# A change to a kernel

A Trainium2 kernel in raw Bass. Each change is traced through the code before it is run; then its result is given, and at the end why.

## The inputs

From the reference program:

~~~python
D_MODEL = 1024
BATCH = 1
SEQ = 256
DEPTH = 2
CHUNK = 64
N_MEM = 256
D_MIX = D_MODEL
D_GLA = D_MIX // 2
D_SGU = D_MIX - D_GLA
GLA_HEADS = 4
D_QK = D_GLA // 2
GLA_DK = D_QK // GLA_HEADS
GLA_DV = D_GLA // GLA_HEADS
GATE_RANK = 16
GATE_TEMP = 16.0
SGU_GROUPS = 4
SGU_BLOCK = 128
SGU_CH = D_SGU // SGU_GROUPS
XATTN_HEADS = 4
XATTN_DH = D_MODEL // XATTN_HEADS
N_EXPERTS = 16
N_EXPERT_GROUPS = 4
EXPERTS_PER_GROUP = N_EXPERTS // N_EXPERT_GROUPS
TOP_K = 2
D_EXPERT = D_MODEL // 2
DN_ALPHA = (2.0 * DEPTH) ** 0.25
DN_BETA = (8.0 * DEPTH) ** -0.25
LN_EPS = 1e-5
RMS_EPS = 1e-6
D_IN = 2 * D_QK + 2 * D_GLA + GATE_RANK + 2 * D_SGU
N_EVEN = (DEPTH + 1) // 2
N_ODD = DEPTH // 2
HEAD_DIM = 64
NEG = -1e30
BIG = 1e30
NORM_EPS = 1e-6
N_BUCKETS = 32
MAX_DISTANCE = 1024
N_BIAS_HEADS = 8
NSA_HEADS = 8
NSA_KV_HEADS = 2
NSA_GROUP = NSA_HEADS // NSA_KV_HEADS
CMP_LEN = 32
CMP_STRIDE = 16
CMP_HIDDEN = 256
SLC_BLOCK = 64
SLC_TOPN = 16
NSA_WINDOW = 512
NSA_QBLOCK = 128
def setup_inputs(seed=0):
    out = dict(first_inputs(seed))
    for name, value in second_inputs(seed + 1).items():
        if name != "x":
            out[name + "_2"] = value
    return out
def setup_inputs(seed=0):
    import zlib
    import numpy as np
    out = dict(_drawn_inputs(seed))
    spreads = {}
    factors = {'final_norm_2': 2.877,
     'norm_mix_2': 3.256,
     'nsa_pos_k_2': 8.0,
     'mla_q_norm_2': 6.135,
     'mla_kv_norm_2': 6.065,
     'swa_sinks_2': 8.0}
    for name, (base, spread) in spreads.items():
        noise = np.random.default_rng([zlib.crc32(name.encode()), seed]).standard_normal(out[name].shape)
        drawn = base * np.exp(spread * noise) if base else spread * noise
        out[name] = jnp.asarray(drawn.astype(out[name].dtype))
    for name, factor in factors.items():
        out[name] = (out[name] * factor).astype(out[name].dtype)
    return out
~~~

## The kernel

This version passes the check below. Parts that the changes do not touch are left out, as marked.

~~~python
from contextlib import ExitStack
import numpy as np
import concourse.bass as bass
from concourse import mybir
F32 = mybir.dt.float32
F32R = mybir.dt.float32r
I32 = mybir.dt.int32
ALU = mybir.AluOpType
ACT = mybir.ActivationFunctionType
AX = mybir.AxisListType
P = 128
S = 256
NT = S // P
D = 1024
# ... lines 15 to 24 left out
HID = 512
HC = HID // P
# ... lines 27 to 33 left out
PIECE = 4096
HALF = PIECE // 2
HI_RING = 4
NBANK = 8
CAP = P // 2
# ... lines 39 to 44 left out
ADA_COLS = 6 * D // P
ADA_EACH = 1
ADA_LOADS = ADA_COLS // ADA_EACH
ADA_FRONT = 8
ADA_LATE = 5
ADA_PLAN = [{"key": 2, "gate": 4, "mixed": 2, "out": 4, "query": 8, "xo": 4},
            {"key": 3, "gate": 7, "mixed": 1, "out": 4, "query": 5, "xo": 4}]
ADA_EARLY = [2 * (plan["key"] + plan["gate"] + plan["mixed"]) for plan in ADA_PLAN]
# ... lines 53 to 56 left out
NPIECES = 2 * (NLIN1 + NMOE) + NLIN_EVEN + NMOE + NLIN_ODD + NMOE
MOE_FIRST = {"0": NLIN1, "1": 2 * NLIN1 + NMOE, "e": 2 * NLIN1 + 2 * NMOE + NLIN_EVEN,
# ... lines 59 to 62 left out
TAGS = ("0", "1", "e", "o")
MOE_LAYER = {tag: n for n, tag in enumerate(TAGS)}
LINEAR = {"0": FIRST_LAYER, "1": FIRST_LAYER, "e": EVEN_LAYER, "o": ODD_LAYER}
# ... lines 66 to 77 left out
ROUNDS = {tag: rounds_of(tag) for tag in TAGS}
SETS = {tag: sets_of(tag) for tag in TAGS}
SET_OF = {tag: {r: (j, s) for j, of in enumerate(SETS[tag]) for s, r in enumerate(of)} for tag in TAGS}
MOE_PIECES = {tag: [(what, r, h) for what, r in round_order(len(ROUNDS[tag])) for h in range(len(ROUNDS[tag][r]))]
              for tag in TAGS}
WHAT = {"g": 0, "u": 1, "d": 2}
Y_BASE = {tag: sum(len(ROUNDS[t]) for t in TAGS[:n]) for n, tag in enumerate(TAGS)}
def split_halves():
    halves, parts = [], {}
# ... lines 87 to 93 left out
def ring_plan():
    slot, full, need = [], [], []
    held, landed = [-1] * SLOTS, [0] * SLOTS
    for tag in TAGS:
        first, linear = MOE_FIRST[tag], LINEAR[tag]
# ... lines 99 to 114 left out
    before = SPLIT_HALVES[n - HI_RING] + 1 if n >= HI_RING else 0
# ... lines 116 to 128 left out
PARAM, PARAM_N = layout([
# ... lines 130 to 186 left out
class Banks:
    def __init__(self, full, drained):
        self.full, self.drained = full, drained
        self.count = [0] * NBANK
        self.next = 0
        self.jobs = {}
# ... lines 193 to 196 left out
        self.jobs[name] = (b, self.count[b])
    def wait_full(self, eng, name):
        b, n = self.jobs[name]
        eng.wait_ge(self.full[b], n)
# ... lines 201 to 217 left out
def program(nc, weights, ada, cst, prm, vecs, x_in, xT_in, memT_in, out, scratch):
    ctx = ExitStack()
    with ctx:
        def sb(name, *shape):
            return ctx.enter_context(nc.sbuf_tensor(name, [P, *shape], F32))
        def sem(name):
            return ctx.enter_context(nc.semaphore(name))
# ... lines 225 to 236 left out
        work, work_parts = halves_view("work", 14336)
        mod_rows = sb("mod_rows", 2, D)
        small = sb("small", 736)
        psum = [ctx.enter_context(nc.psum_tensor(f"bank{b}", [P, 512], F32)) for b in range(NBANK)]
        silu_row = sb("silu_row", D)[:, :]
        def cut(t, at, *shape):
            n = int(np.prod(shape))
            ap = t[:, at:at + n]
            if len(shape) == 2:
                return ap.rearrange("p (a b) -> p a b", a=shape[0])
            if len(shape) == 3:
                return ap.rearrange("p (a b c) -> p a b c", a=shape[0], b=shape[1])
            return ap
# ... lines 250 to 259 left out
        GL = 6144
# ... lines 261 to 276 left out
        EX = GL
        esig = cut(work, EX, 2, HID)
        eh = cut(work, EX + 1024, 2, HID)
        ehT = cut(work, EX + 2048, 2, HC, P)
# ... lines 281 to 395 left out
        y_hi_ready = sem("y_hi_ready")
        banks = Banks([sem(f"bank_full{i}") for i in range(NBANK)],
                      [sem(f"bank_drained{i}") for i in range(NBANK)])
# ... lines 399 to 431 left out
        OUTS = [(T, n) for n in range(2) for T in range(NT)]
        def cross_units(tag):
            out = []
            for hp in range(2):
                for T in range(NT):
                    t = slice(T * P, (T + 1) * P)
                    out.append(dict(
# ... lines 439 to 443 left out
                        first=True, last=True, o=f"{tag}.o.{hp}.{T}", regions=4,
                        halves=[o_[:, 4 * hp:4 * hp + 4, t] for o_ in o_parts]))
            return out
        def pair_units(tag, q, branches, chunk0):
            out = []
            for i in range(PAIRS):
                for T in range(NT):
                    t = slice(T * P, (T + 1) * P)
                    for b, (kf, vf, n, g, biases, sink) in enumerate(branches):
                        nk_ = n or (T + 1) * P
                        tiles = 1 if n else T + 1
                        out.append(dict(
# ... lines 456 to 460 left out
                            first=b == 0, last=b == len(branches) - 1, o=f"{tag}.o.{i}.{T}",
                            regions=1, dest=oT[:, chunk0 + i:chunk0 + i + 1, t]))
# ... lines 463 to 488 left out
        def mla_units():
            out = []
            for i in range(2):
                for T in range(NT):
                    t = slice(T * P, (T + 1) * P)
                    n = (T + 1) * P
                    out.append(dict(
# ... lines 496 to 498 left out
                                 (qrT[:, i, t], krz[:, a, 0:n])] for a in range(2)],
                        pv=[(a, a, kt, lv[:, kt, (2 * i + a) * P:(2 * i + a + 1) * P])
                            for a in range(2) for kt in range(T + 1)],
                        first=True, last=True, o=f"mla.o.{i}.{T}", regions=2,
                        dest=oT[:, 2 * i:2 * i + 2, t]))
            return out
        def numbered(units, first):
            for k, u in enumerate(units):
# ... lines 507 to 514 stand in the diff
            return tokens[j % 2][:, c0:c0 + 2, 0:width], t[:, :].rearrange("p (c n) -> p c n", c=2)[:, :, 0:width]
        def picked(tag, j, n):
            return NT * (2 * (5 * MOE_LAYER[tag[0]] + j) + n)
        def gathered_ahead(tag, r):
            of = [j for j, rs in enumerate(SETS[tag[0]]) if j > 1 and rs[0] == r + 2]
            return of[0] if of else None
        def ring_slot(j):
            return ring[:, j, :] if j < RING else \
                hi_plain[:, 2 * (j - RING):2 * (j - RING) + 2, :].rearrange("p a b -> p (a b)")
        class Part:
            def __init__(self, name, h):
                m, n = PARTS[name]
                self.slot, self.full = SLOT[m], FULL[m]
                self.n = n + h + 1
                self.free = hi_free(n + h)
                self.raw = ring[:, self.slot, h * HALF:(h + 1) * HALF]
                self.hi = hi_ring[:, (self.n - 1) % HI_RING, :]
                self.lo = ring_parts[:, self.slot, h * HALF:(h + 1) * HALF]
# ... lines 533 to 538 stand in the diff
        def rest_slot(k):
            return ring_slot(RING + k % 2)
        def rest_full(tag, k):
            return rest_loaded[tag[0]][k % 2], 16 * (k // 2 + 1)
        block = ctx.enter_context(nc.Block())
        @block.tensor
        def _(pe):
            taken = [0]
            release = [0]
            owed = [0]
            def piece():
# ... lines 550 to 552 left out
                release[0] += owed[0]
                owed[0] = 2
                return ring[:, SLOT[m], :]
            def split_piece(name):
# ... lines 557 to 560 left out
                release[0] += owed[0]
                owed[0] = 2
                parts = [Part(name, h) for h in range(2)]
                return [[side(p).rearrange("p (c n) -> p c n", c=DC // 2) for p in parts]
                        for side in (lambda p: p.hi, lambda p: p.lo)]
            def mm(o, lhsT, rhs, start, stop):
                ins = nc.tensor.matmul(o, lhsT, rhs, start=start, stop=stop)
                if release[0] and not stop:
                    ins.then_inc(halves_done, release[0])
                    release[0] = 0
                return ins
            def begin(name):
                if name not in banks.jobs:
                    banks.add(name)
                banks.wait_free(pe, name)
                return psum[banks.jobs[name][0]]
            def end(name, ins):
                ins.then_inc(banks.full[banks.jobs[name][0]], 1)
            def ready(name):
                banks.wait_drained(pe, name)
            def product(name, parts, fresh=None):
                bank = begin(name)
                for n, (c0, c1, rows, pairs) in enumerate(parts):
                    for k, (a, b) in enumerate(pairs):
                        if fresh and n == 0 and k % 6 == 0:
                            ready(f"{fresh}.{k // 6}")
                        ins = mm(bank[0:rows, c0:c1], a, b, k == 0, k == len(pairs) - 1)
                end(name, ins)
            def transposes(name, pairs):
                bank = begin(name)
                for c0, c1, rows, src in pairs:
                    k = src.shape[0]
                    ins = nc.tensor.transpose(bank[0:rows, c0:c1], src, ident[0:k, 0:k])
                end(name, ins)
            def columns(w, n=512):
                return w[:, 0:DC * n].rearrange("p (c n) -> p c n", c=DC)
            def natural(name, T, rhs, src=xT, n=512, at=0):
                product(name, [(at, at + n, P, [(src[:, c, T * P:(T + 1) * P], rhs(c)) for c in range(DC)])])
            def transposed(name, cols, src=xT):
                product(name, [(k * S, (k + 1) * S, f(0).shape[-1] if len(f(0).shape) == 2 else P,
                                [(f(c), src[:, c, :]) for c in range(DC)]) for k, f in enumerate(cols)])
            def moving(w, T, at, n, x_parts=x_parts):
                hi, lo = (lambda c, k=k: w[k][c // 4][:, c % 4, at:at + n] for k in range(2))
                t = slice(T * P, (T + 1) * P)
                return [pair for c in range(DC) for pair in ((x_parts[0][:, c, t], hi(c)), (x_parts[0][:, c, t], lo(c)),
                                                             (x_parts[1][:, c, t], hi(c)))]
            def still(w, m, x_parts=x_parts):
                hi, lo = (lambda c, k=k: w[k][c // 4][:, c % 4, m * P:(m + 1) * P] for k in range(2))
                return [pair for c in range(DC) for pair in ((hi(c), x_parts[0][:, c, :]), (lo(c), x_parts[0][:, c, :]),
                                                             (hi(c), x_parts[1][:, c, :]))]
# ... lines 611 to 619 left out
            def turn(tag, src, norm=None, halves=None):
                for q in range(DC // 2):
                    if norm and q in (0, DC // 4):
                        pe.wait_ge(x_ready, norm) if q else pe.wait_ge(x_half, halves)
                    transposes(f"{tag}.{q}", [(j * S + T * P, j * S + (T + 1) * P, P,
                                               src[:, T, (2 * q + j) * P:(2 * q + j + 1) * P])
# ... lines 626 to 658 left out
            def turn_rows(tag, src, n):
                names = [f"{tag}.{q}" for q in range(DC // 2)]
                into = [begin(name) for name in names]
                for T in range(NT):
                    pe.wait_ge(x_row, NT * n + T + 1)
                    for q, name in enumerate(names):
# ... lines 665 to 670 left out
                        if T == NT - 1:
                            end(name, ins)
                for name in names:
                    ready(name)
            def attention(units, between=None, before_values=None):
                n = len(units)
                for k in range(n + 4):
# ... lines 678 to 682 left out
                    if 3 <= k <= n + 2:
                        u = units[k - 3]
                        pe.wait_ge(att_prob, u["n"] + 1)
                        src = aP(u)
                        transposes(u["name"] + ".t", [
                            ((2 * a + kt) * P, (2 * a + kt + 1) * P, u["kp"], src[:, a, kt * P:kt * P + u["kp"]])
# ... lines 689 to 691 left out
                    if k >= 4:
                        u = units[k - 4]
                        if u["first"]:
                            begin(u["o"])
                        bank = psum[banks.jobs[u["o"]][0]]
                        ready(u["name"] + ".t")
                        src = aPT[:, u["n"] % 2, :, :]
                        for j, (r, a, kt, v) in enumerate(u["pv"]):
                            fresh = u["first"] and (j == 0 or u["pv"][j - 1][0] != r)
                            done = u["last"] and (j == len(u["pv"]) - 1 or u["pv"][j + 1][0] != r)
                            ins = mm(bank[:, r * P:(r + 1) * P], v, src[0:u["kp"], 2 * a + kt, :], fresh, done)
                        if u["last"]:
                            end(u["o"], ins)
            def experts(tag, between=None):
                layer, kinds, sets = MOE_LAYER[tag[0]], ROUNDS[tag[0]], SETS[tag[0]]
                last = len(kinds) - 1
# ... lines 708 to 713 left out
                def gather(j):
                    pe.wait_ge(pick_ready, picked(tag, j, 1))
                    for name, c0, width in gather_jobs(tag, j):
                        product(name, [(c * 2 * P, (c + 1) * 2 * P, P,
                                        [(src[:, T, (c0 + c) * P:(c0 + c + 1) * P],
                                          pick_parts[:, T, 0:width].unsqueeze(1).broadcast_to([P, 2 * P // width, width]))
                                         for src in (src_hi, src_lo(tag)) for T in range(NT)]) for c in range(2)])
# ... lines 721 to 729 left out
                def take(what, r, h):
                    assert MOE_PIECES[tag[0]][taken[0] - MOE_FIRST[tag[0]]] == (what, r, h), (what, r, h)
                    m = taken[0]
                    taken[0] += 1
                    pe.wait_ge(slot_full[SLOT[m]], FULL[m])
                    return ring_slot(SLOT[m])
                def sides(what, r, h, chunks):
                    if len(kinds[r]) == 1:
                        w = take(what, r, h).rearrange("p (c n) -> p c n", c=chunks)
                        return [(range(chunks), slice(0, P), w)]
                    w = take(what, r, h).rearrange("p (a c n) -> p a c n", a=2, c=chunks // 2)
                    return [(range(chunks // 2 * h, chunks // 2 * (h + 1)), slice(CAP * a, CAP * (a + 1)), w[:, a])
                            for a in range(2)]
                def gate_up(what, r, parts=None, fresh={}):
                    name = f"{tag}.{what}{r}"
                    for h in range(len(kinds[r])) if parts is None else parts:
                        o = begin(name) if h == 0 else psum[banks.jobs[name][0]]
                        of = sides(what, r, h, DC)
                        for k, c in enumerate(of[0][0]):
                            if c in fresh:
                                ready(fresh[c])
                            for _, cols, w in of:
                                ins = mm(o[cols, :], tokens_of(tag, r)[:, c, cols], w[:, k, :], c == 0, c == DC - 1)
                        release[0] += 2
                        if c == DC - 1:
                            end(name, ins)
# ... lines 756 to 761 stand in the diff
                    for h in range(len(kinds[r])) if parts is None else parts:
# ... lines 763 to 783 stand in the diff
                gather(0)
                gate(0)
                places(0)
                gate_up("u", 0)
                if between:
                    between()
                gather(1)
                places(1)
                turn_hidden(0)
                down(0)
                gate(1)
                gate_up("u", 1)
                scatter(0)
                for r in range(1, last):
# ... lines 798 to 801 left out
                    if r < last - 1:
                        down(r)
                        if gathered_ahead(tag, r):
                            gather(gathered_ahead(tag, r))
                            places(gathered_ahead(tag, r))
                        gate_up("u", r + 1)
                        scatter(r)
                    else:
                        gate_up("u", r + 1)
# ... lines 811 to 820 stand in the diff
                pe.wait_ge(control_ready, layer + 1)
                over = pe.value_load(control[0:1, layer:layer + 1], min_val=0, max_val=NEXP)
                with pe.If(over > 0):
                    for b in range(NBANK):
                        pe.wait_ge(banks.drained[b], banks.count[b])
                    def single(o, a, b, start, stop):
                        return nc.tensor.matmul(o, a, b, start=start, stop=stop)
                    for e in range(NEXP):
                        for k in range(2):
                            pe.wait_ge(*rest_full(tag, 3 * e + k))
                            w = columns(rest_slot(3 * e + k))
                            for T in range(NT):
                                for c in range(DC):
                                    ins = single(psum[2 * k + T][:, :], xT[:, c, T * P:(T + 1) * P], w[:, c, :], c == 0, c == DC - 1)
                            ins.then_inc(rest_used, 1)
                        pe.wait_ge(rest_hidden, NT * (NEXP * layer + e + 1))
                        for T in range(NT):
                            for c in range(HC):
                                ins = nc.tensor.transpose(psum[T][:, c * P:(c + 1) * P], eh[:, T, c * P:(c + 1) * P], ident)
# ... lines 840 to 842 left out
                        w = rest_slot(3 * e + 2).rearrange("p (c n) -> p c n", c=HC)
                        for k, (T, n) in enumerate(OUTS):
                            for c in range(HC):
                                ins = single(psum[4 + k][:, :], ehT[:, T, c, :], w[:, c, n * 512:(n + 1) * 512],
                                             e == 0 and c == 0, e == NEXP - 1 and c == HC - 1)
# ... lines 848 to 857 left out
            def queries_and_keys(tg):
# ... lines 859 to 861 left out
                q_bank, k_bank = begin(f"{tg}.q"), begin(f"{tg}.k")
                def queries(m, rows):
                    for c in rows:
                        ins = mm(q_bank[:, m * S:(m + 1) * S], w[:, c, m * P:(m + 1) * P], xT[:, c, :], c == 0, c == DC - 1)
                    return ins
                def keys(T, rows):
                    for c in rows:
                        ins = mm(k_bank[:, T * S:(T + 1) * S], xT[:, c, T * P:(T + 1) * P], w[:, c, 256:512], c == 0, c == DC - 1)
# ... lines 870 to 877 left out
                end(f"{tg}.q", queries(1, range(DC)))
                keys(0, range(4, 8))
                ins = keys(1, range(DC))
                end(f"{tg}.k", ins)
            def first_layer(l):
# ... lines 883 to 886 left out
                else:
                    for q in range(DC // 2):
                        ready(f"{l - 1}.turn3.{q}")
# ... lines 890 to 898 left out
                def memory_values(q):
                    w = columns(piece())
                    for T in range(NT):
                        natural(f"{tg}.xv.{T}.{q}", T, lambda c: w[:, c, :], src=memT)
                def memory_keys(q):
                    w = columns(piece())
                    for j in range(2):
                        transposed(f"{tg}.xk.{2 * q + j}",
                                   [lambda c, m=m: w[:, c, m * P:(m + 1) * P] for m in (2 * j, 2 * j + 1)], src=memT)
# ... lines 908 to 1101 left out
        def _(act):
            step = Steps(act, act_steps)
            def fn(o, i, f, **kw):
                return nc.scalar.activation(o, i, f, **kw)
# ... lines 1106 to 1119 left out
            def split(name):
                for h in range(2):
                    part = Part(name, h)
                    act.wait_ge(slot_full[part.slot], part.full)
                    if part.free:
                        act.wait_ge(halves_done, part.free)
                    fn(part.hi, part.raw, ACT.Identity).then_inc(hi_ready, 1)
# ... lines 1127 to 1129 left out
            def turned_high(tag, hi):
                for q in range(DC // 2):
                    banks.wait_full(act, f"{tag}.{q}")
                    fn(hi[:, 2 * q:2 * q + 2, :], psum[banks.jobs[f"{tag}.{q}"][0]][:, :].rearrange("p (a b) -> p a b", a=2),
                       ACT.Identity).then_inc(turn_hi, 1)
            def x_hi(tag, q):
                banks.wait_drained(act, f"{tag}.{q}")
                fn(x_parts[0][:, 2 * q:2 * q + 2, :], xT[:, 2 * q:2 * q + 2, :], ACT.Identity).then_inc(parts_hi, 1)
# ... lines 1138 to 1153 left out
            def attention(units, between=None):
                def exps(u):
                    act.wait_ge(att_max, u["n"] + 1)
                    i = u["n"] % 2
                    b = banks.jobs[u["name"] + ".s"][0]
                    for a in range(2):
                        src = psum[b][:, a * S:a * S + u["nk"]] if u["bias"] is None else aS[:, i, a, 0:u["nk"]]
                        ins = fn(aP(u)[:, a, 0:u["nk"]], src, ACT.Exp, bias=nm[:, i, a:a + 1],
# ... lines 1162 to 1164 left out
                    if u["sink"] is not None:
                        es = sm("es", 2, 2)[:, i, :]
                        ins = fn(es, es, ACT.Exp)
# ... lines 1168 to 1178 left out
                def output_high(u):
                    if "halves" in u:
                        banks.wait_full(act, u["o"])
                        fn(u["halves"][0], psum[banks.jobs[u["o"]][0]][:, :].rearrange("p (a b) -> p a b", a=4), ACT.Identity) \
# ... lines 1183 to 1192 left out
            def src_high(tag, T, ready_row):
                act.wait_ge(x_row, ready_row)
                fn(src_hi[:, T, :], (x if tag[0] in "01" else mix)[:, T, :], ACT.Identity).then_inc(src_split, 1)
            def scaled(T):
                fn(mix[:, T, :], x[:, T, :], ACT.Identity, scale=ALPHA).then_inc(src_split, 1)
# ... lines 1198 to 1214 left out
            def squares(first, rows):
                for n, T in enumerate(rows):
                    act.wait_ge(sum_row, first + n + 1)
                    fn(mix[:, T, :], x[:, T, :], ACT.Square, accum_out=stat_in[:, T:T + 1]).then_inc(squared, 1)
            def experts(tag, between=None):
                layer, kinds, sets = MOE_LAYER[tag[0]], ROUNDS[tag[0]], SETS[tag[0]]
                last = len(kinds) - 1
                def gathered(j):
                    for name, c0, width in gather_jobs(tag, j)[0::2]:
                        to, _ = gathered_part(tag, j, c0, width, psum[0])
                        carry(name, [(to, lambda t: gathered_part(tag, j, c0, width, t)[1])])
                def places(j):
# ... lines 1227 to 1231 left out
                    else:
                        carry(f"{tag}.sg{j}", [(slot_gate[a * CAP:(a + 1) * CAP, home:home + n],
                                                lambda t, a=a: t[a * CAP:(a + 1) * CAP, a:2 * n:2]) for a in range(2)])
                def sig(r):
                    whole(esig[:, r % 2, :], f"{tag}.g{r}", ACT.Silu)
                def hidden(r):
                    whole(ehT[:, r % 2, :, :], f"{tag}.hT{r}")
                def y_hi(r):
# ... lines 1240 to 1246 stand in the diff
                act.wait_ge(rows_out, 128)
                sig(0)
                if between:
                    between()
                gathered(1)
                places(1)
                hidden(0)
                y_hi(0)
                sig(1)
                for r in range(1, last):
                    hidden(r)
                    sig(r + 1)
                    if r == last - 1:
# ... lines 1260 to 1264 left out
                y_hi(last)
                act.wait_ge(control_ready, layer + 1)
                over = act.value_load(control[0:1, layer:layer + 1], min_val=0, max_val=NEXP)
                with act.If(over > 0):
                    def load(k):
                        if k < REST:
                            act.dma_start(rest_slot(k), weights[MOE_FIRST[tag[0]] + k]).then_inc(rest_loaded[tag[0]][k % 2], 16)
                    load(0)
                    load(1)
                    for e in range(NEXP):
                        act.wait_ge(rest_used, REST * layer + 3 * e + 1)
                        load(3 * e + 2)
                        for T in range(NT):
                            fn(esig[:, T, :], psum[T][:, :], ACT.Silu).then_inc(rest_sig, 1)
# ... lines 1279 to 1281 left out
                        for T in range(NT):
                            fn(ehT[:, T, :, :], psum[T][:, :].rearrange("p (c n) -> p c n", c=HC), ACT.Identity).then_inc(rest_hid, 1)
# ... lines 1284 to 1305 left out
            fn(pad_w, pad_w, ACT.Exp).then_inc(pads_fn, 1)
            act.wait_ge(pads_in, 2)
            fn(sm("pads"), sm("pads"), ACT.Ln).then_inc(pads_fn, 1)
            act.wait_ge(c_loaded, 16)
            fn(silu_row, silu_row, ACT.Silu).then_inc(silu_c, 1)
            act.wait_ge(ones_set, 1)
            for l in range(DEPTH):
# ... lines 1313 to 1320 left out
                step(fn(gE, gE, ACT.Exp, scale=-1.0))
                fn(gE, gE, ACT.Ln, bias=1.0).then_inc(gla_log, 1)
# ... lines 1323 to 1357 left out
                fn(rA, rA, ACT.Exp).then_inc(router_exp, 1)
# ... lines 1359 to 1441 left out
        def _(dve):
# ... lines 1443 to 1445 left out
            def drained(name, ins):
                ins.then_inc(banks.drained[banks.jobs[name][0]], 1)
# ... lines 1448 to 1455 left out
            def tt(o, a, b, op):
                return v.tensor_tensor(o, a, b, op)
# ... lines 1458 to 1465 left out
            def split(name):
                for h in range(2):
                    part = Part(name, h)
                    dve.wait_ge(hi_ready, part.n)
                    tt(part.lo, part.raw, part.hi, ALU.subtract).then_inc(lo_ready, 1)
            def x_lo(first):
                for q in range(DC // 2):
                    dve.wait_ge(parts_hi, first + q + 1)
                    two = slice(2 * q, 2 * q + 2)
                    tt(x_parts[1][:, two, :], xT[:, two, :], x_parts[0][:, two, :], ALU.subtract).then_inc(parts_lo, 1)
            def turned(tag, dest=None):
                dest = xT if dest is None else dest
                for q in (1, 3):
                    p_ = bank(f"{tag}.{q}")
                    drained(f"{tag}.{q}", v.tensor_copy(dest[:, 2 * q:2 * q + 2, :],
                                                        p_[:, :].rearrange("p (a b) -> p a b", a=2)))
            turns = [0]
            def turned_low(tag, hi, lo):
                for q in range(DC // 2):
# ... lines 1485 to 1488 left out
                    tt(lo[:, two, :], p_[:, :].rearrange("p (a b) -> p a b", a=2), hi[:, two, :], ALU.subtract) \
                        .then_inc(banks.drained[banks.jobs[f"{tag}.{q}"][0]], 1)
            norms = [0]
            def layer_norm(src):
# ... lines 1493 to 1499 left out
                eps(slice(0, 2), mv_[:, :, 1], 1.0, LN_EPS).then_inc(var_ready, 1)
                vectors_loaded()
                cols = [slice(h * 512, (h + 1) * 512) for h in range(2)]
# ... lines 1503 to 1529 left out
            def residual_rows(tag, l, loads):
                bn, mv_ = sm("bn", 2, 2 * 6), sm("mv", 2, 2)
                cols = [slice(h * 512, (h + 1) * 512) for h in range(2)]
                for T in range(NT):
# ... lines 1534 to 1541 left out
                    eps(slice(T, T + 1), mv_[:, T, 1:2], 1.0, LN_EPS).then_inc(var_ready, 1)
# ... lines 1543 to 1566 left out
            def attention(units, between=None):
# ... lines 1568 to 1600 left out
                def outputs(u):
                    if "halves" in u:
                        outs[0] += 1
                        dve.wait_ge(att_hi, outs[0])
                        hi, lo = u["halves"]
                        drained(u["o"], tt(lo, psum[banks.jobs[u["o"]][0]][:, :].rearrange("p (a b) -> p a b", a=4), hi,
                                           ALU.subtract))
                    elif u["last"]:
                        p_ = bank(u["o"])
                        r = u["regions"]
                        drained(u["o"], v.tensor_copy(u["dest"], p_[:, 0:r * P].rearrange("p (a b) -> p a b", a=r)))
# ... lines 1612 to 1622 left out
            def route(tag, bname, first):
                v.tensor_copy(before_parts, cs("before"))
                v.tensor_copy(ones_parts, cs("ones"))
                src_low(tag)
                if first:
# ... lines 1628 to 1631 left out
                    tt(rA, rA, r2a.unsqueeze(2).broadcast_to([P, 2, 16]), ALU.subtract).then_inc(router_in, 1)
# ... lines 1633 to 1668 left out
            def positions(tag):
# ... lines 1670 to 1681 left out
                for src, dest in ((slot, slot_at(tag)), (gate_of, gate_at(tag))):
                    step(tt(sorted_sums, at.unsqueeze(1).broadcast_to([P, NT, NEXP, NEXP]),
                            src.unsqueeze(2).broadcast_to([P, NT, NEXP, NEXP]), ALU.mult))
                    step(v.tensor_reduce(dest, sorted_sums, AX.X, ALU.add))
            def without_place(tag):
                layer, room = MOE_LAYER[tag[0]], sm("room")
                if tag[0] in SORTED:
                    step(v.tensor_scalar(room, sm("pos"), 2.5, float(CAP), ALU.is_gt, ALU.mult))
                    step(v.tensor_scalar(sm("key"), sm("pos"), 4.5, float(CAP), ALU.is_gt, ALU.mult))
                    step(tt(room, room, sm("key"), ALU.subtract))
                    step(v.tensor_scalar(room, room, float(CAP), None, ALU.add))
                else:
                    step(v.memset(room, float(CAP)))
# ... lines 1695 to 1702 left out
            def src_low(tag):
# ... lines 1704 to 1706 left out
                step(tt(src_lo(tag), plain[:, :, :], src_hi, ALU.subtract))
            def experts(tag, between=None):
                layer, kinds, sets = MOE_LAYER[tag[0]], ROUNDS[tag[0]], SETS[tag[0]]
                total, last = ysum(tag), len(kinds) - 1
                def picks(j):
                    first, n = kinds[sets[j][0]][0], sum(len(kinds[r]) for r in sets[j])
                    rows = P if len(kinds[sets[j][0]]) == 1 else CAP
                    for dest in (pick_parts, pick):
                        for T in range(NT):
                            tt(dest[:, T, 0:n * rows].rearrange("p (s n) -> p s n", s=n),
                               cs("iota")[:, 0:rows].unsqueeze(1).broadcast_to([P, n, rows]),
                               (slot_at(tag) if j else slot)[:, T, first:first + n].unsqueeze(2).broadcast_to([P, n, rows]),
                               ALU.is_equal).then_inc(pick_ready, 1)
                def gathered(j):
                    for name, c0, width in gather_jobs(tag, j)[1::2]:
                        to, got = gathered_part(tag, j, c0, width, bank(name))
                        v.tensor_copy(to, got).then_inc(banks.drained[banks.jobs[name][0]], 1)
                def h(r):
                    banks.wait_drained(dve, f"{tag}.g{r}")
                    p_ = bank(f"{tag}.u{r}")
                    banks.wait_drained(dve, f"{tag}.sg{SET_OF[tag[0]][r][0]}")
                    home = home_of(tag, r)
# ... lines 1729 to 1744 stand in the diff
                        part = total[:, T, n * 512:(n + 1) * 512]
                        tt(part, p_[:, :], part, ALU.add).then_inc(banks.drained[banks.jobs[name][0]], 1)
                picks(0)
                p_ = bank(f"{tag}.count")
                drained(f"{tag}.count", v.tensor_copy(sm("counts"), p_[:, 0:NEXP]))
                gathered(0)
                if tag[0] in SORTED:
                    positions(tag)
# ... lines 1753 to 1761 left out
                y_lo(0)
                h(1)
                picks(2)
                scattered(0)
                for r in range(1, last):
                    if r < last - 1:
                        y_lo(r)
                        if gathered_ahead(tag, r):
                            gathered(gathered_ahead(tag, r))
                    h(r + 1)
                    if r == last - 1:
                        y_lo(r)
# ... lines 1774 to 1784 stand in the diff
                        dve.wait_ge(rest_sig, NT * (NEXP * layer + e + 1))
                        dve.wait_ge(rest_used, REST * layer + 3 * e + 2)
                        for T in range(NT):
                            v.scalar_tensor_tensor(out=eh[:, T, :], in0=psum[2 + T][:, :], scalar=rest[:, T, e:e + 1],
                                                   in1=esig[:, T, :], op0=ALU.mult, op1=ALU.mult).then_inc(rest_hidden, 1)
                    dve.wait_ge(rest_used, REST * (layer + 1))
                    for T, n, name in scatter_names(tag, last):
                        banks.wait_drained(dve, name)
                    for k, (T, n) in enumerate(OUTS):
                        part = total[:, T, n * 512:(n + 1) * 512]
                        ins = tt(part, psum[4 + k][:, :], part, ALU.add)
# ... lines 1796 to 1801 left out
                for T, n, name in scatter_names(tag, last):
# ... lines 1803 to 1813 left out
            def modulation_bias(l):
                assert adas[0] == ADA_COLS * (l + 1), adas[0]
                dve.wait_ge(ada_summed, ADA_COLS * (l + 1))
                cols = sm("modc", 2, ADA_COLS)[:, l, :]
                step(tt(cols, cols, pr("ada_b", 2, ADA_COLS)[:, l, :], ALU.add))
            def sum_squares(cols, parts, junk):
                for k, part in enumerate(parts):
                    step(v.tensor_tensor_reduce(out=junk(k), in0=part, in1=part, scale=1.0, scalar=0.0,
                                                op0=ALU.mult, op1=ALU.add, accum_out=stat_in[:, cols + k:cols + k + 1]))
# ... lines 1823 to 1826 left out
            def squared_rows(first):
                for T in range(NT):
                    dve.wait_ge(squared, first + T + 1)
                    eps(slice(T, T + 1), stat_in[:, T:T + 1], 1.0 / D, RMS_EPS).then_inc(var_ready, 1)
            def adaptive_norm(tag, layer, gain, scale, shift):
                step(gained(layer, gain, scale))
                if tag[0] == "e":
# ... lines 1834 to 1836 left out
                    eps(slice(0, 2), stat_in[:, 0:2], 1.0 / D, RMS_EPS).then_inc(var_ready, 1)
# ... lines 1838 to 1858 left out
            def gated_rows(tag, turn):
                for T in range(NT):
                    for q in range(2):
                        p_ = bank(f"{tag}.{T}.{q}")
                        c = slice(q * 512, (q + 1) * 512)
# ... lines 1864 to 1866 left out
                    eps(slice(T, T + 1), stat_in[:, T:T + 1], 1.0 / D, RMS_EPS).then_inc(var_ready, 1)
                    rstd(1)
                    for q in range(2):
                        c = slice(q * 512, (q + 1) * 512)
# ... lines 1871 to 1899 left out
            tt(pad_w, pad_w, pad_max.unsqueeze(3).broadcast_to([P, 2 * NT, 8, 33]), ALU.subtract).then_inc(pads_in, 1)
# ... lines 1901 to 1908 left out
            for l in range(DEPTH):
# ... lines 1910 to 1922 left out
                tt(gg, gg, gE, ALU.subtract).then_inc(gla_g, 1)
# ... lines 1924 to 1938 left out
                eps(slice(0, 8), mvb[:, :, 1], 1.0, LN_EPS).then_inc(var_ready, 1)
# ... lines 1940 to 1986 left out
                eps(slice(0, 8), stat_in[:, 0:8], 1.0 / P, RMS_EPS).then_inc(var_ready, 1)
# ... lines 1988 to 2005 left out
                if l == 0:
                    v.tensor_copy(onehot_parts[0:33, :], cs("onehot")[0:33, :])
                    step(v.tensor_copy(rel_parts[0:33, 0, :], pr("rel_table")[0:33, :]))
                    tt(rel_parts[0:33, 1, :], pr("rel_table")[0:33, :], rel_parts[0:33, 0, :], ALU.subtract).then_inc(rel_ready, 1)
# ... lines 2010 to 2059 left out
            eps(slice(2, 4), stat_in[:, 2:4], 1.0 / 128, RMS_EPS).then_inc(var_ready, 1)
# ... lines 2061 to 2118 left out
        def _(pool):
# ... lines 2120 to 2126 left out
            def load_row(dest, first):
                pool.dma_start(dest, scratch[8, first * P:first * P + D].partition_broadcast(P)).then_inc(row_loaded, 16)
# ... lines 2129 to 2143 left out
            def load_rows(l, rows):
                for k in rows:
                    early = k < ADA_EARLY[l]
                    last = k - (ADA_FRONT if early else ADA_LATE)
                    if last >= (0 if early else ADA_EARLY[l]):
                        pool.wait_ge(ada_summed, ADA_COLS * l + last + 1)
# ... lines 2150 to 2159 left out
            for l in range(DEPTH):
# ... lines 2161 to 2164 left out
                first, second = ADA_EARLY[l] + 2, ADA_EARLY[l] + 2 * ADA_PLAN[l]["out"] + ADA_LATE
                load_rows(l, range(first))
# ... lines 2167 to 2169 left out
                load_rows(l, range(first, second))
# ... lines 2171 to 2203 left out
        def _(sp):
            def load(m):
                if NEED[m]:
                    sp.wait_ge(halves_done, NEED[m])
                sp.dma_start(ring_slot(SLOT[m]), weights[m]).then_inc(slot_full[SLOT[m]], 16)
            def load_expert(tag, m, found):
                first = MOE_FIRST[tag]
                what, r, h = MOE_PIECES[tag][m - first]
                for p in ROUNDS[tag][r]:
                    if tag in SORTED and p >= 2 and p not in found:
                        k = SORTED.index(tag)
                        sp.wait_ge(order_ready, k + 1)
                        found[p] = sp.value_load(order[0:1, k * NEXP + p:k * NEXP + p + 1], min_val=0, max_val=3 * (NEXP - 1))
# ... lines 2217 to 2223 stand in the diff
                    if p in found:
                        src = weights[bass.ds(found[p] + (first + WHAT[what]), 1), :, cols].rearrange("m p n -> p (m n)")
                    else:
                        src = weights[first + 3 * p + WHAT[what], :, cols]
                    sp.dma_start(dest, src).then_inc(full, 16)
            sp.dma_start(ring[:, 0, 0:HALF], weights[0, :, 0:HALF]).then_inc(first_half, 16)
            sp.dma_start(ring[:, 0, HALF:PIECE], weights[0, :, HALF:PIECE]).then_inc(slot_full[0], 16)
            for tag in TAGS:
                found = {}
                for m in range(MOE_FIRST[tag] - len(LINEAR[tag]), MOE_FIRST[tag]):
                    if m == 1:
                        sp.wait_ge(slot_full[0], 16)
                    if m == 2:
                        sp.wait_ge(setup_loaded, 32)
                    if m:
                        load(m)
                for m in range(MOE_FIRST[tag], MOE_FIRST[tag] + NMOE):
                    load_expert(tag, m, found)
            for T in range(NT):
                sp.wait_ge(out_ready, T + 1)
                sp.dma_start(out[T * P:(T + 1) * P, :], mix[:, T, :]).then_inc(out_stored, 16)
            sp.wait_ge(out_stored, 16 * NT)
def chunks(w):
# ... lines 2247 to 2250 left out
def layouts(a):
    weights = np.zeros((NPIECES, P, PIECE), np.float32)
    at = [0]
    def put(*parts):
        col = 0
        for part in parts:
            weights[at[0], :, col:col + part.shape[1]] = part
            col += part.shape[1]
        at[0] += 1
    def put_cols(w):
        full = np.zeros((D, -(-w.shape[1] // 512) * 512), np.float32)
        full[:, :w.shape[1]] = w
        for q in range(full.shape[1] // 512):
            put(chunks(full[:, q * 512:(q + 1) * 512]))
    def put_experts(g, u, d):
        for k in range(NEXP):
            for w in (g, u, d):
                put(chunks(w[k]))
# ... lines 2269 to 2289 left out
    put(chunks(a["nsa_ck_w1_2"][0]))
    put(chunks(a["nsa_cv_w1_2"][0]))
# ... lines 2292 to 2300 left out
    put(chunks(a["mla_w_q_up_2"][0]), a["mla_w_kv_up_2"][0])
# ... lines 2302 to 2307 left out
    def param(name, v):
        lo, hi = PARAM[name]
# ... lines 2310 to 2361 left out
~~~

## The check

Each version is built for the chip and then run in the instruction-level simulator with its race detector on. The run must end, and the outputs must be finite and agree with the reference within bounds. A version can fail by a data race, a semaphore race, a deadlock, NaN or inf, wrong values, a read of memory that it has not written, or a refusal by the build. The simulator fills memory that was never written with NaN and refuses most reads of bytes that still belong to an earlier tile. The race detector takes semaphore waits and drains, with what follows from them, as order. Queue order serves between TensorE's matmuls and transposes, except in the row-tile case below; on another engine it does not order a compute instruction's write after an earlier compute instruction's read, whatever the distance. It also counts as data races, when nothing orders them, two engines on one PSUM bank and 32-partition quadrant, reads included; two matmuls from different row tiles of one tiling mode into one bank and quadrant; and two Pool instructions in which different Q7 cores both read or both write the same 16 partitions, the cores being counted from each operand's start partition. A wait on an engine's compute instruction covers its earlier compute instructions. Most reads of SBUF or PSUM bytes last written under another tensor's name are refused, padding included.

## Change 1, to the kernel above

~~~diff
--- before.py
+++ after.py
@@ -507,8 +507,8 @@
                 u["n"] = first + k
             return units
         ATT = {"0.x": 0, "1.x": 4, "nsa": 8, "moba": 32, "mla": 40, "swa": 44}
-        def scatter_names(tag, r):
-            return [(T, n, f"{tag}.sc{r}.{T}.{n}") for T, n in OUTS]
+        def scatter_names(tag, r, halves=(0, 1)):
+            return [(T, n, f"{tag}.sc{r}.{T}.{n}") for T, n in OUTS if n in halves]
         def gather_jobs(tag, j):
             return [(f"{tag}.x{j}.{q}", 2 * q, P * len(SETS[tag[0]][j])) for q in range(DC // 2)]
         def gathered_part(tag, j, c0, width, t):
@@ -533,6 +533,10 @@
         YACC = 4096
         def y_parts(tag):
             return cut(work_parts, YACC, D), cut(work_parts, 13312 if tag[0] in "01" else EX + 4992, D)
+        def y_half(tag, r, n):
+            if n == 0 and r == len(ROUNDS[tag[0]]) - 1:
+                return cut(work_parts, 5248, 512), cut(work_parts, EX + 3456, 512)
+            return [y[:, n * 512:(n + 1) * 512] for y in y_parts(tag)]
         def ysum(tag):
             return mix[:, :, :] if tag[0] in "01" else cut(work, 12288, NT, D)
         REST = NEXP * 3
@@ -756,6 +760,16 @@
                 def turn_hidden(r):
                     ready(f"{tag}.u{r}")
                     transposes(f"{tag}.hT{r}", [(j * P, (j + 1) * P, P, eh[:, r % 2, j * P:(j + 1) * P]) for j in range(HC)])
+                def down_columns(n):
+                    ready(f"{tag}.hT{last}")
+                    o = begin(f"{tag}.{last}.{n}.y")
+                    w = take("d", last, n).rearrange("p (a c n) -> p a c n", a=2, c=HC)
+                    for c in range(HC):
+                        for a in range(2):
+                            cols = slice(CAP * a, CAP * (a + 1))
+                            ins = mm(o[cols, :], ehT[:, last % 2, c, cols], w[:, a, c, :], c == 0, c == HC - 1)
+                    end(f"{tag}.{last}.{n}.y", ins)
+                    release[0] += 2
                 def down(r, parts=None):
                     ready(f"{tag}.hT{r}")
                     names = [f"{tag}.{r}.{n}.y" for n in range(2)]
@@ -763,21 +777,19 @@
                         o = [begin(name) if h == 0 else psum[banks.jobs[name][0]] for name in names]
                         of = sides("d", r, h, HC)
                         chunks = list(enumerate(of[0][0]))
-                        final = chunks[-1][1] == HC - 1
-                        for n, (k, c) in ([(n, kc) for n in range(2) for kc in chunks] if final and r == last else
-                                          [(n, kc) for kc in chunks for n in range(2)]):
+                        for n, (k, c) in [(n, kc) for kc in chunks for n in range(2)]:
                             for _, cols, w in of:
                                 ins = mm(o[n][cols, :], ehT[:, r % 2, c, cols], w[:, k, n * 512:(n + 1) * 512],
                                          c == 0, c == HC - 1)
                             if c == HC - 1:
                                 end(names[n], ins)
                         release[0] += 2
-                def scatter(r):
-                    for T, n, name in scatter_names(tag, r):
+                def scatter(r, halves=(0, 1)):
+                    for T, n, name in scatter_names(tag, r, halves):
                         if T == 0:
                             ready(f"{tag}.{r}.{n}.y")
                         product(name, [(0, 512, P, [(place_parts[:, home_of(tag, r), T * P:(T + 1) * P],
-                                                     y[:, n * 512:(n + 1) * 512]) for y in y_parts(tag)])])
+                                                     y) for y in y_half(tag, r, n)])])
                 def gate(r, parts=None):
                     j, s_ = SET_OF[tag[0]][r]
                     gate_up("g", r, parts, {c0: name for name, c0, _ in gather_jobs(tag, j)} if s_ == 0 else {})
@@ -811,10 +823,11 @@
                         down(r, (0,))
                         turn_hidden(r + 1)
                         down(r, (1,))
-                down(last, (0,))
+                down_columns(0)
                 scatter(last - 1)
-                down(last, (1,))
-                scatter(last)
+                scatter(last, (0,))
+                down_columns(1)
+                scatter(last, (1,))
                 assert release[0] == 0
                 assert taken[0] == MOE_FIRST[tag[0]] + NMOE
                 owed[0] = 0
@@ -1240,7 +1253,7 @@
                     for n in range(2):
                         name = f"{tag}.{r}.{n}.y"
                         banks.wait_full(act, name)
-                        fn(y_parts(tag)[0][:, n * 512:(n + 1) * 512], psum[banks.jobs[name][0]][:, :], ACT.Identity) \
+                        fn(y_half(tag, r, n)[0], psum[banks.jobs[name][0]][:, :], ACT.Identity) \
                             .then_inc(y_hi_ready, 1)
                 gathered(0)
                 places(0)
@@ -1729,16 +1742,15 @@
                     v.scalar_tensor_tensor(out=eh[:, r % 2, :], in0=p_[:, :], scalar=slot_gate[:, home:home + 1],
                                            in1=esig[:, r % 2, :], op0=ALU.mult, op1=ALU.mult).then_inc(
                         banks.drained[banks.jobs[f"{tag}.u{r}"][0]], 1)
-                def y_lo(r):
-                    for n in range(2):
+                def y_lo(r, halves=(0, 1)):
+                    for n in halves:
                         name = f"{tag}.{r}.{n}.y"
-                        c = slice(n * 512, (n + 1) * 512)
                         dve.wait_ge(y_hi_ready, 2 * (Y_BASE[tag[0]] + r) + n + 1)
-                        hi, lo = y_parts(tag)
-                        tt(lo[:, c], psum[banks.jobs[name][0]][:, :], hi[:, c], ALU.subtract) \
+                        hi, lo = y_half(tag, r, n)
+                        tt(lo, psum[banks.jobs[name][0]][:, :], hi, ALU.subtract) \
                             .then_inc(banks.drained[banks.jobs[name][0]], 1)
-                def scattered(r):
-                    for T, n, name in scatter_names(tag, r):
+                def scattered(r, halves=(0, 1)):
+                    for T, n, name in scatter_names(tag, r, halves):
                         if r:
                             banks.wait_drained(dve, f"{tag}.sc{r - 1}.{T}.{n}")
                         p_ = bank(name)
@@ -1774,11 +1786,15 @@
                     j, s_ = SET_OF[tag[0]][r + 1]
                     if s_ == 0 and j + 1 < len(sets):
                         picks(j + 1)
-                    scattered(r)
+                    if r < last - 1:
+                        scattered(r)
                 over = dve.value_load(control[0:1, layer:layer + 1], min_val=0, max_val=NEXP)
                 def last_round():
-                    y_lo(last)
-                    scattered(last)
+                    y_lo(last, (0,))
+                    scattered(last - 1)
+                    scattered(last, (0,))
+                    y_lo(last, (1,))
+                    scattered(last, (1,))
                 with dve.If(over > 0):
                     last_round()
                     for e in range(NEXP):
@@ -2217,7 +2233,15 @@
                 if NEED[m]:
                     sp.wait_ge(halves_done, NEED[m])
                 into, full = ring_slot(SLOT[m]), slot_full[SLOT[m]]
+                by_columns = what == "d" and r == len(ROUNDS[tag]) - 1
                 for a, p in enumerate(ROUNDS[tag][r]):
+                    if by_columns:
+                        dest = into[:, a * HALF:(a + 1) * HALF].rearrange("p (c n) -> p c n", c=HC)
+                        e = bass.ds(found[p] + (first + WHAT[what]), 1) if p in found else \
+                            slice(first + 3 * p + WHAT[what], first + 3 * p + WHAT[what] + 1)
+                        src = weights[e, :, :].rearrange("m p (c n) -> p (m c) n", c=HC)[:, :, h * 512:(h + 1) * 512]
+                        sp.dma_start(dest, src).then_inc(full, 16)
+                        continue
                     one = len(ROUNDS[tag][r]) == 1
                     dest = into if one else into[:, a * HALF:(a + 1) * HALF]
                     cols = slice(0, PIECE) if one else slice(h * HALF, (h + 1) * HALF)
~~~

### Trace

1. The hunks in order.
 - `scatter_names` gains a `halves` filter on n.
 - `y_half` is new. For n = 0 of the last round it returns `work_parts` 5248..5760 (hi) and EX+3456 = 9600..10112 (lo). Otherwise it returns the old slices.
 - `down_columns(n)` is new on TensorE: one output half per weight piece, into its own bank.
 - `down` loses its special ordering for the last round, and `scatter` gains `halves` and `y_half`.
 - The tail of `experts` on TensorE becomes down_columns(0), scatter(last-1), scatter(last,(0,)), down_columns(1), scatter(last,(1,)).
 - ScalarE `y_hi` writes `y_half(...)[0]`.
 - VectorE `y_lo` and `scattered` gain `halves`.
 - VectorE moves `scattered(last - 1)` into `last_round`.
 - `load_expert` loads the last round's "d" pieces by output columns.

2. Do the loaded bytes match what TensorE reads? A down weight is 512 by 1024, so a piece holds 4 chunks of 1024 per partition, 4096 in all. The source `"m p (c n) -> p (m c) n"` with c = 4 gives n = 1024, and `h * 512:(h + 1) * 512` takes half h. The destination is `into[:, a * HALF:(a + 1) * HALF]`, 2048 = 4 x 512. The reader uses `"p (a c n) -> p a c n", a=2, c=HC`, giving n = 512. Expert a, chunk c, columns of half n all agree.

3. Is the merge `(m c)` legal, since m steps a whole piece? In both forms of `e` the slice has m = 1, so no m step is ever taken. The existing source `"m p n -> p (m n)"` has the same form with a size-1 m. The innermost run is 512 contiguous floats, 4 per partition, far below 65,535 descriptors per engine. Partitions lead with 128.

4. Does the completion count of the slot change? A two-expert round issued two DMAs per piece before, each `.then_inc(full, 16)`. The new branch also issues one per expert, two in all, then `continue`. FULL keeps its meaning. The last round must have two experts: `take("d", last, n)` runs for n = 0 and 1 and asserts against MOE_PIECES, and the old tail likewise took parts 0 and 1. The order of pieces is the same.

5. Does `down_columns` accumulate correctly? For c = 0..3 and a = 0, 1, columns 0:64 and 64:128 of `ehT[:, last % 2, c]` go to partitions 0:64 and 64:128 of one bank. These are different quadrants, and the PSUM page says groups in different quadrants are independent. Each group starts at c == 0 and stops at c == 3. K is 128, so no separate row tiles are involved. `ready(f"{tag}.hT{last}")` orders the read of `ehT`.

6. Is the release of ring halves intact? `mm` attaches a pending release to the first matmul that is not a stop. The release of down(last-1,(1,)) goes out on the c = 0 matmul of down_columns(0). That call adds 2, flushed by the first (hi) matmul of scatter(last-1). down_columns(1) adds 2, flushed by scatter(last,(1,)). `assert release[0] == 0` holds. TensorE matmuls complete in program order, so the release follows the reads of that piece.

7. Can the banks deadlock? The body of `Banks.add` is left out; a rotation over eight is a working supposition. Number the jobs from u(last) = 0: y(last-1) = 1, 2; hT(last) = 3; y0 = 4; sc(last-1) = 5..8; sc(last) half 0 = 9, 10; y1 = 11; half 1 = 12, 13. Then 8 needs 0 drained (by `h`), 9 and 10 need 1 and 2 (`y_lo(last-1)`), and 11 needs 3 (ScalarE). 12 needs 4 (`y_lo(last, (0,))`), and 13 needs 5 (`scattered(last - 1)`).
 VectorE runs y_lo half 0, scattered(last-1), scattered half 0, y_lo half 1, scattered half 1. Each waits only on TensorE work whose bank needs are met earlier in that list. There is no cycle. The total is still ten jobs in the tail.

8. Could ScalarE overwrite an operand of scatter(last-1)? y0 now fills before scatter(last-1) is issued, so `y_hi(last)` for n = 0 may run during those matmuls. `y_half` sends it to 5248..5760, clear of the hi accumulator at 4096..5120. Its lo goes to 9600..10112, clear of `ehT` (8192..9216), of 11136..12160 for e/o and of 13312..14336 for 0/1. For e/o `ysum` begins at 12288, also clear.
 Half 1 still uses 4608..5120 and its old lo. Its write waits on y1 full, which follows scatter(last-1) on TensorE, so those reads have completed. VectorE's lo write waits on `y_hi_ready`, which inherits that order.

9. Who else owns 5248..5760 and 9600..10112? The layout of those parts of `work` is in left-out lines, so a live resident such as `place_parts` cannot be excluded by print. What is printed bears on order: any earlier TensorE reader is covered by y0's full wait. Any VectorE use up to h(last) is covered through the drain of u(last), turn_hidden and hT. After h(last) VectorE runs y_lo(last-1), which lies at the old addresses; `picks` cannot run there, since no set follows the last round's. The bytes are written and read through `work_parts`, with all 512 columns written before the scatter reads them.

10. Are the new bytes ordered before scatter reads? `if T == 0: ready(f"{tag}.{r}.{n}.y")` still runs, because the filter keeps (0, n) before (1, n). That wait is met by VectorE's lo subtraction, which itself waited on ScalarE's hi. Both operands are therefore complete.

11. Does moving `scattered(last - 1)` lose an order on `total`? scattered(last-1) waits the drain of sc(last-2). scattered(last, halves) waits `sc{last-1}.{T}.{n}`, now issued just above it in `last_round`. The printed If calls `last_round()` first; the other branch is left out. The old `last_round` also had to run in both cases, so the same call sites carry the moved work. No `step` count sits inside `scattered` or `y_lo`, so tracing it twice does not skew a counter.

12. Does the overflow path reuse something too early? ScalarE loads rest pieces only after `y_hi(last)`, hence after y1 full and all weight reads. TensorE first waits all `banks.drained`. The overflow's `esig`, `eh` and `ehT` at 6144..9216 miss the new buffers, as does `psum` use after the drains.

13. `y_hi_ready` values: `2 * (Y_BASE + r) + n + 1`, one increment per half in n order on ScalarE. Splitting y_lo into two calls keeps the same thresholds.

14. Weighing: no printed line yields a fault. The riskiest new access is ScalarE's early write of y0 hi while scatter(last-1) reads. It is closed by `return cut(work_parts, 5248, 512), cut(work_parts, EX + 3456, 512)`, whose ranges avoid every printed resident. The remaining doubt is an unseen resident of those two ranges, which would give wrong values or a race. The forecast is a pass.

Verdict before the run: it passes the check (chance of passing: 77 in 100).

### Result

The version passed the check.

## Why change 1 passed

A near version failed with a data race:

~~~text
RaceCondition: Single-core race (core 0)
WRITE(work_parts_55) without proper synchronization with prior op READ(work_parts_55) which is PE instruction #1410, but this WRITE is only synchronized with PE instructions through #1407.
Prior Instruction I-1818 :  PE Matmult wait:S[bank_drained6]>=21 out=[dt.float32@bank6_set:[[512, 128], [1, 512]]] in=[dt.float32r@work_parts_55_set+4096:[[14336, 128], [1, 512]], dt.float32r@work_parts_55_set+11008:[[14336, 128], [1, 128]]] start_tensor_calc=True stop_tensor_calc=False tile_size=(128, 128) tile_position=(0, 0) 
[cut]
~~~

From that version to this one:

~~~diff
--- before.py
+++ after.py
@@ -534,4 +534,8 @@
         def y_parts(tag):
             return cut(work_parts, YACC, D), cut(work_parts, 13312 if tag[0] in "01" else EX + 4992, D)
+        def y_half(tag, r, n):
+            if n == 0 and r == len(ROUNDS[tag[0]]) - 1:
+                return cut(work_parts, 5248, 512), cut(work_parts, EX + 3456, 512)
+            return [y[:, n * 512:(n + 1) * 512] for y in y_parts(tag)]
         def ysum(tag):
             return mix[:, :, :] if tag[0] in "01" else cut(work, 12288, NT, D)
@@ -786,5 +790,5 @@
                             ready(f"{tag}.{r}.{n}.y")
                         product(name, [(0, 512, P, [(place_parts[:, home_of(tag, r), T * P:(T + 1) * P],
-                                                     y[:, n * 512:(n + 1) * 512]) for y in y_parts(tag)])])
+                                                     y) for y in y_half(tag, r, n)])])
                 def gate(r, parts=None):
                     j, s_ = SET_OF[tag[0]][r]
@@ -1250,5 +1254,5 @@
                         name = f"{tag}.{r}.{n}.y"
                         banks.wait_full(act, name)
-                        fn(y_parts(tag)[0][:, n * 512:(n + 1) * 512], psum[banks.jobs[name][0]][:, :], ACT.Identity) \
+                        fn(y_half(tag, r, n)[0], psum[banks.jobs[name][0]][:, :], ACT.Identity) \
                             .then_inc(y_hi_ready, 1)
                 gathered(0)
@@ -1742,8 +1746,7 @@
                     for n in halves:
                         name = f"{tag}.{r}.{n}.y"
-                        c = slice(n * 512, (n + 1) * 512)
                         dve.wait_ge(y_hi_ready, 2 * (Y_BASE[tag[0]] + r) + n + 1)
-                        hi, lo = y_parts(tag)
-                        tt(lo[:, c], psum[banks.jobs[name][0]][:, :], hi[:, c], ALU.subtract) \
+                        hi, lo = y_half(tag, r, n)
+                        tt(lo, psum[banks.jobs[name][0]][:, :], hi, ALU.subtract) \
                             .then_inc(banks.drained[banks.jobs[name][0]], 1)
                 def scattered(r, halves=(0, 1)):
~~~

The change puts the new `down_columns(0)`, which completes half 0, ahead of `scatter(last - 1)`. Half 0 of the last round can therefore leave PSUM while the previous round's y is still an operand. `y_hi` waits only on `banks.wait_full(act, name)`, set by the last matmul of `down_columns(0)`, and that orders nothing issued later on TensorE. What keeps it right is `return cut(work_parts, 5248, 512), cut(work_parts, EX + 3456, 512)`: hi goes to 5248..5760 and lo to 9600..10112, away from the old operands.

The near version lacks `y_half` and writes hi through `y_parts`, at 4096..4608. Its message names a TensorE read of 512 columns at `work_parts_55_set+4096`, instruction #1410, and a write ordered only through #1407. That fits `down_columns(0)` ending at #1407 and #1410 being the hi matmul for T = 1 of `scatter(last - 1)`. The writer is not named in the part shown; of the lines that differ, only ScalarE's `y_hi` writes those bytes. The old lo write, behind only that hi, would have the same hazard (not run apart).

The rule, from the message and the check's text: a compute instruction's write needs semaphore waits or drains, or what follows from them, that cover an earlier compute instruction's read of the same bytes. In the passing kernel before the change, half 0 ended in `down(last, (1,))`, after `scatter(last - 1)`.

On a chip. No chip run of this version is shown, and a pass in the simulator leaves that open.

The trace in hindsight. The forecast was right. Step 8 decided it: y0's full signal comes before `scatter(last - 1)` and so does not cover its reads, and the new ranges keep both writes off its operands. The ranges (4096..5120, 8192..9216, 11136..12160), the ten tail jobs and the release order recount as stated. Step 7 rested on a supposed rotation of banks, step 9 on unseen residents of `work`, and step 11 on an unseen other branch. The pass shows no fault from these in the simulator on the branches that ran; which branch of `over > 0` ran is not printed, and the rotation itself stays a supposition. The near message also shows a stationary operand at 11008..11136, likely `place_parts`, clear of 9600..10112; its start is not printed.

To carry over. When a producer is moved ahead of the consumer of the previous round's data, check whether the wait before its writes covers that consumer's reads; if not, the new result needs a wait that does, or bytes of its own, for every operand written, hi and lo.
